# A change to a kernel

A Trainium2 kernel in Tile. Each change is traced through the code before it is run; then its result is given, and at the end why.

## The inputs

From the reference program:

~~~python
D_MODEL = 1024
BATCH = 1
SEQ = 256
DEPTH = 1
MEM_LEN = 256
SSD_HEADS = 16
SSD_HEAD_DIM = 64
SSD_INNER = SSD_HEADS * SSD_HEAD_DIM
SSD_GROUPS = 4
SSD_STATE = 128
SSD_CONV = 4
SSD_CHUNK = 128
SSD_XBC = SSD_INNER + 2 * SSD_GROUPS * SSD_STATE
ATT_HEADS = 16
ATT_HEAD_DIM = 64
ATT_WIDTH = ATT_HEADS * ATT_HEAD_DIM
KV_RANK = 256
IDX_HEADS = 16
IDX_DIM = 64
TOPK_MAX = 256
Q_BLOCK = 128
MEM_HEADS = 4
MEM_HEAD_DIM = D_MODEL // MEM_HEADS
D_FF = 2816
ALPHA = (2.0 * DEPTH) ** 0.25
BETA = (8.0 * DEPTH) ** -0.25
LN_EPS = 1e-5
RMS_EPS = 1e-6
IN_SPLITS = (D_MODEL, D_MODEL, SSD_INNER, SSD_XBC, SSD_HEADS,
             ATT_WIDTH, KV_RANK, IDX_HEADS * IDX_DIM, IDX_DIM, IDX_HEADS)
D_IN = 2 * D_MODEL + SSD_INNER + SSD_XBC + SSD_HEADS + ATT_WIDTH + KV_RANK + IDX_HEADS * IDX_DIM + IDX_DIM + IDX_HEADS
_first_inputs = first_inputs
_narrow_inputs = first_inputs
DEPTH_2 = 2
CHUNK = 64
N_A_LAYERS = DEPTH_2 // 2
N_B_LAYERS = DEPTH_2 - N_A_LAYERS
TOP_K = 2
def setup_inputs(seed=0):
    out = dict(first_inputs(seed))
    for name, value in second_inputs(seed + 1).items():
        if name != "x":
            out[name + "_2"] = value
    for name, value in third_inputs(seed + 2).items():
        if name != "x":
            out[name + "_3"] = value
    return out
def setup_inputs(seed=0):
    import zlib
    import numpy as np
    out = dict(_drawn_inputs(seed))
    spreads = {}
    factors = {'q_norm_a_3': 8.0,
     'k_norm_a_3': 8.0,
     'q_norm_b_3': 8.0,
     'k_norm_cmp_3': 8.0,
     'k_norm_sel_3': 8.0,
     'k_norm_win_3': 8.0,
     'cmp_pos_k_3': 8.0,
     'cmp_pos_v_3': 6.624}
    for name, (base, spread) in spreads.items():
        noise = np.random.default_rng([zlib.crc32(name.encode()), seed]).standard_normal(out[name].shape)
        drawn = base * np.exp(spread * noise) if base else spread * noise
        out[name] = jnp.asarray(drawn.astype(out[name].dtype))
    for name, factor in factors.items():
        out[name] = (out[name] * factor).astype(out[name].dtype)
    return out
~~~

## The kernel

This version passes the check below. Parts that the changes do not touch are left out, as marked.

~~~python
import math
from contextlib import ExitStack
from functools import partial
import numpy as np
import concourse.bass as bass
import concourse.tile as tile
from concourse import mybir
F32 = mybir.dt.float32
F32R = mybir.dt.float32r
I32 = mybir.dt.int32
U8 = mybir.dt.uint8
AF = mybir.ActivationFunctionType
OP = mybir.AluOpType
# ... lines 14 to 18 left out
class K:
    def __init__(self, tc, ctx, inp):
        self.tc, self.nc, self.inp = tc, tc.nc, inp
        pool = lambda name, bufs, **kw: ctx.enter_context(tc.tile_pool(name=name, bufs=bufs, **kw))
        self.raw = pool("raw", 4)
        self.wh = pool("wh", 4)
        self.wl = pool("wl", 4)
        self.big = pool("big", 12)
        self.work = pool("work", 1)
        self.small = pool("small", 3)
        self.const = pool("const", 1)
        self.mm = pool("mm", 3, space=PSUM)
        self.ps = pool("ps", 5, space=PSUM)
        self.consts = {}
        self.mark = None
        self.pend = []
    def const_in(self, name, queue=None):
        if name not in self.consts:
            src = self.inp["c_" + name]
            t = self.const.tile(list(src.shape), F32, name="c_" + name)
            if queue is not None:
                queue.dma_start(t, src)
            else:
                self.load(t, src)
            self.consts[name] = t
        return self.consts[name]
    def u8(self, dtype=F32, name="u8"):
        return self.big.tile([128, 2048], dtype, name=name, tag="u8")
    def act8(self, dtype=F32, name="u8"):
        return self.u8(dtype, name).rearrange("p (c t) -> p c t", c=8)
    def operand(self, name="u8", c=8):
        return self.u8(F32R, name).rearrange("p (t c n) -> p t c n", c=c, n=128)
    def tok(self, name="u8"):
        return self.u8(F32, name).rearrange("p (t d) -> p t d", t=2)
    def w(self, kb, shape=None, dtype=F32, name="w"):
        t = self.work.tile([128, 256 * kb], dtype, name=name, tag=f"w{kb}", bufs={1: 7, 2: 4, 4: 5}[kb])
        if shape is None or len(shape) == 1:
            return t if shape is None else t[:, :shape[0]]
        names = "abcd"[:len(shape)]
        return t[:, :int(np.prod(shape))].rearrange(f"p ({' '.join(names)}) -> p {' '.join(names)}", **dict(zip(names, shape)))
    def bcast(self, src, n, name):
        t = self.w(1 if n <= 256 else 4, [n], F32, name)
        self.load(t, bass.AP(tensor=src.tensor, offset=src.offset, ap=[[0, 128], [1, n]]))
# ... lines 62 to 68 left out
    def split(self, H, L, src):
        self.nc.scalar.copy(H, src)
        self.nc.vector.tensor_tensor(L, src, H, op=OP.subtract)
    def weights(self, w, k0, g, cols):
        segs = cols if isinstance(cols, list) else [cols]
        n = sum(m for _, m in segs)
        raw = self.raw.tile([128, 2048], F32, name="wr")
        rv = raw[:, :g * n].rearrange("p (g n) -> p g n", g=g)
        o = 0
        for c0, m in segs:
            if callable(w):
                self.mark = w(rv[:, :, o:o + m], k0, g, c0, m)
            else:
                src = w[k0 * 128:(k0 + g) * 128, c0:c0 + m].rearrange("(g p) n -> p g n", p=128)
# ... lines 83 to 86 left out
        for j in range(0, g, per):
            m = min(per, g - j)
            H = self.wh.tile([128, 1024], F32R, name="wh")
            L = self.wl.tile([128, 1024], F32R, name="wl")
# ... lines 91 to 94 left out
        todo, self.pend = self.pend, []
# ... lines 96 to 99 left out
        self.pend = [f for f in [f() for f in todo] if callable(f)]
# ... lines 101 to 103 left out
    def linear(self, xs, w, cols, evac, tiles=2, rows=128):
        nc = self.nc
        kn = len(xs)
        for blk in cols:
            segs = blk if isinstance(blk, list) else [blk]
            n = sum(m for _, m in segs)
            sub = [(c, min(512, n - c)) for c in range(0, n, 512)]
            acc = [[self.mm.tile([128, 512], F32, name="mm") for _ in sub] for _ in range(tiles)]
            step = 8 if n <= 256 else min(4, 2048 // n)
            group = 8 if tiles == 2 else step
            starts = [0] + list(range(kn % group or group, kn, group))
            for k0, k1 in zip(starts, starts[1:] + [kn]):
                g = k1 - k0
                ws = []
                for j in range(0, g, step):
                    ws += self.weights(w, k0 + j, min(step, g - j), blk)
                for t in range(tiles):
                    for j in range(g):
                        h, l = (v[:, t, :rows] for v in xs[k0 + j])
                        first, last = k0 + j == 0, k0 + j == kn - 1
                        wh, wl = ws[j]
                        for i, (c, m) in enumerate(sub):
                            p = acc[t][i][:rows, :m]
                            nc.tensor.matmul(p, h, wh[:, c:c + m], start=first, stop=False)
                            nc.tensor.matmul(p, h, wl[:, c:c + m], start=False, stop=False)
                        for i, (c, m) in enumerate(sub):
                            nc.tensor.matmul(acc[t][i][:rows, :m], l, wh[:, c:c + m], start=False, stop=last)
            col = lambda i: segs[i][0] if len(segs) == len(sub) else segs[0][0] + sub[i][0]
            self.evacuate([partial(evac, t, col(i), sub[i][1], acc[t][i][:rows, :sub[i][1]]) for t in range(tiles) for i in range(len(sub))])
    def linear_t(self, xs, w, cols, evac, pairs=False):
        nc = self.nc
        kn = len(xs)
        for blk in cols:
            c0, n = self.extent(blk)
            m = n // 128
            acc = [self.mm.tile([128, 2, 256], F32, name="mm") for _ in range((m + 1) // 2)]
            for k0 in range(0, kn, 4):
                g = min(4, kn - k0)
                ws = self.weights(w, k0, g, blk)
                for i in range(m):
                    s = slice(i * 128, i * 128 + 128)
                    o = acc[i // 2][:, i % 2].rearrange("p (t n) -> p t n", t=2)
                    for j in range(g):
                        h, l = xs[k0 + j]
                        k = k0 + j
                        wh, wl = ws[j]
                        first = k == 0 and i % 2 == 0
# ... lines 151 to 160 left out
    def transpose_split(self, src, t, out, c0, n, pool=None):
        nc = self.nc
        ident = self.const_in("ident")
        for c in range(0, n, 4):
            m = min(4, n - c)
            p = (pool or self.ps).tile([128, 4, 128], F32, name="ps" if pool is None else "mm")
            for j in range(m):
                nc.tensor.transpose(p[:, j], src[:, (c + j) * 128:(c + j + 1) * 128], ident)
            a = c0 + c
            H, L = out
            self.split(H[:, t, a:a + m], L[:, t, a:a + m], p[:, :m])
# ... lines 172 to 190 left out
    def setup(self):
        ident = self.const_in("ident", self.nc.scalar)
        self.mask = self.const.tile([128, 128], F32R, name="mask")
        self.nc.vector.tensor_scalar(self.mask, ident, NEG, None, op0=OP.mult)
        self.mhalf = self.const.tile([128, 1], F32, name="mhalf")
        self.nc.gpsimd.memset(self.mhalf, -0.5)
        one = self.const.tile([128, 1], F32, name="ones")
        self.nc.gpsimd.memset(one, 1.0)
        self.ones = one.to_broadcast([128, 128])
        self.nc.scalar.copy(self.small.tile([128, 1], F32, name="first"), one)
# ... lines 201 to 216 left out
    def residual_norm(self, x, alpha, eps, gb, out):
        nc = self.nc
        st = {}
        def evac(t, c0, n, p):
            if t not in st:
                st[t] = (self.w(4, name="res"), self.small.tile([128, 2, 6], F32, name="bn"))
            r, s = st[t]
            nc.vector.scalar_tensor_tensor(r[:, c0:c0 + n], x[:, t, c0:c0 + n], alpha, p, op0=OP.mult, op1=OP.add)
            nc.vector.bn_stats(s[:, c0 // 512], r[:, c0:c0 + n])
            if c0 + n == D:
                self.normalize(r, s, eps, gb, out[:, t])
        return evac
    def ffn(self, xs, w_in, w_out, hidden, make):
        nc = self.nc
        n = hidden // 128
        tiles = [(self.operand("hh"), self.operand("hl")) for _ in range((n + 7) // 8)]
        for c0 in range(0, hidden, 512):
            w = min(512, hidden - c0)
            sg = self.w(4, [2, 512], name="sg")
            def gate(t, c, m, p):
# ... lines 237 to 243 left out
            if c0 == 0:
                evac = make()
        self.linear(self.pairs(tiles, n), w_out, [(0, 512), (512, 512)], evac)
    def load_rows(self, src, kb, name):
        t = self.w(kb, list(src.shape[1:]), F32, name)
        self.load(t, src)
        return t
# ... lines 251 to 264 left out
    def sigmoid(self, out, x, half=0.5):
# ... lines 266 to 287 left out
def attend64(k, t, q, key, addend, value, finish, more=None):
    nc = k.nc
    ident = k.const_in("ident")
# ... lines 291 to 293 left out
    po = k.ps.tile([128, 8, 64], F32, name="ps")
    for q4 in range(0, 8, 4):
        pp = [k.ps.tile([128, 2, 256], F32, name="ps") for _ in range(2)]
# ... lines 297 to 310 left out
        pt = k.w(4, [4, 2, 128], F32, "pt")
        for s in range(nk):
            tp = k.ps.tile([128, 4, 128], F32, name="ps")
# ... lines 314 to 316 left out
        for i in range(4):
            h = q4 + i
            for s in range(nk):
                nc.tensor.matmul(po[:, h], pt[:, i, s], value(h, s), start=(h == 0 and s == 0), stop=(s == nk - 1),
                                 skip_group_check=True)
# ... lines 322 to 324 left out
def dsa(k, xs, sm, w_in, kv_norm_w, w_uk, w_uv):
    nc = k.nc
    ident = k.const_in("ident")
# ... lines 328 to 339 left out
            p = k.ps.tile([128, 4, 128], F32, name="ps")
# ... lines 341 to 346 left out
    for t in range(2):
        c = sm[:, t, 16:272]
        junk = k.w(1, name="junk")
        ss = k.small.tile([128, 1], F32, name="ss")
        nc.vector.scalar_tensor_tensor(junk, c, 1.0, c, op0=OP.mult, op1=OP.mult, accum_out=ss)
# ... lines 352 to 358 left out
        p = k.ps.tile([128, 2, 256], F32, name="ps")
# ... lines 360 to 369 left out
    def load_uv(dst, k0, g, c0, n):
        h0, nh = c0 // 64, n // 64
        for i in range(g):
            src = w_uv[h0:h0 + nh, (k0 + i) * 128:(k0 + i) * 128 + 128].rearrange("h p d -> p h d")
# ... lines 374 to 380 left out
    for t in range(2):
        ns = 128 * t + 128
        ts = slice(t * 128, t * 128 + 128)
        acc = k.w(1, name="acc")
        for q4 in range(0, 16, 4):
            for odd in range(2):
                p = k.ps.tile([128, 2, 256], F32, name="ps")
# ... lines 388 to 428 left out
    p = k.ps.tile([128, 512], F32, name="ps")
    nc.tensor.transpose(p[:, :80], rows[:80], k.const_in("ident")[:80, :80])
# ... lines 431 to 433 left out
def ssd_conv(k, xs, w_in, cw, xc, half):
    nc = k.nc
    def evac(c0, p):
        c = (c0 - 3072) // 128
        o = xc[half][:, c % 8]
        tap = lambda j: cw[:, 16 * j + c:16 * j + c + 1]
        nc.scalar.activation(o, p, AF.Identity, bias=cw[:, 64 + c:65 + c], scale=tap(3))
        for d in (1, 2, 3):
            nc.vector.scalar_tensor_tensor(o[:, d:], p[:, :256 - d], tap(3 - d), o[:, d:], op0=OP.mult, op1=OP.add)
        k.silu(o, o, 256)
    k.linear_t(xs, w_in, blocks(3072 + half * 1024, 4096 + half * 1024), evac)
def ssd(k, sm, xc, sz, dt_bias, a_log, d_skip, norm_w):
    nc = k.nc
    ident, tri = k.const_in("ident"), k.const_in("tri")
    small = lambda name, shape=(2, 16): k.small.tile([128] + list(shape), F32, name=name, bufs=1)
    dtb, al, ds = small("dtb", (16,)), small("al", (16,)), small("ds", (16,))
    for t, src in ((dtb, dt_bias), (al, a_log), (ds, d_skip)):
        k.load(t, bass.AP(tensor=src.tensor, offset=src.offset, ap=[[0, 128], [1, 16]]))
    raw = small("raw")
# ... lines 453 to 458 left out
    p = k.ps.tile([128, 512], F32, name="ps")
# ... lines 460 to 474 left out
            p = k.ps.tile([128, 4, 128], F32, name="ps")
# ... lines 476 to 489 left out
    p = k.ps.tile([128, 4, 128], F32, name="ps")
# ... lines 491 to 493 left out
    for g in range(0, 4, 2):
        p = k.ps.tile([128, 2, 256], F32, name="ps")
        for i in range(2):
            nc.tensor.matmul(p[:, i], bt[:, g + i], xde[:, 4 * (g + i):4 * (g + i) + 4], start=(i == 0), stop=True,
                             skip_group_check=True)
        nc.any.tensor_copy(st[:, g:g + 2], p)
    for t in range(2):
        ts = slice(t * 128, t * 128 + 128)
        p = k.ps.tile([128, 4, 128], F32, name="ps")
# ... lines 503 to 506 left out
        for g in range(4):
            p = k.ps.tile([128, 4, 128], F32, name="ps")
            for i in range(4):
                h = 4 * g + i
                nc.tensor.matmul(p[:, i], a[:, t, h:h + 1].to_broadcast([128, 128]), tri, start=(i == 0), stop=True,
                                 skip_group_check=True)
# ... lines 513 to 518 left out
            p = k.ps.tile([128, 2, 256], F32, name="ps")
            for i in range(4):
                h = 4 * g + i
                nc.tensor.matmul(p[:, 0, i * 64:i * 64 + 64], m[:, i], xdt[:, t, h * 64:h * 64 + 64], start=(i == 0), stop=True,
                                 skip_group_check=True)
            nc.vector.tensor_tensor(yo, yo, p[:, 0], op=OP.add)
            if t:
                p = k.ps.tile([128, 2, 256], F32, name="ps")
# ... lines 527 to 532 left out
    for t in range(2):
        ss = k.small.tile([128, 4], F32, name="ss4")
        rs = k.small.tile([128, 4], F32, name="rs4")
        for g in range(4):
            o = slice(g * 256, g * 256 + 256)
            nc.vector.tensor_tensor(y[:, t, o], y[:, t, o], sz[:, t, o], op=OP.mult)
            junk = k.w(1, name="junk")
# ... lines 540 to 553 left out
def memory_xattn(k, xs, kt, v, w_mq, w_mo, evac, values):
# ... lines 555 to 561 left out
            p = k.ps.tile([128, 2, 256], F32, name="ps")
# ... lines 563 to 570 left out
    ident = k.const_in("ident")
    sums, pes, pts = ([None] * 4 for _ in range(3))
# ... lines 573 to 579 left out
    def turn(n):
        p = k.ps.tile([128, 2, 2, 128], F32, name="ps")
        for i in range(2):
            for s in range(2):
                nc.tensor.transpose(p[:, i, s], pes[n][:, i, s * 128:s * 128 + 128], ident)
        pts[n] = k.w(4, [2, 2, 128], F32, "pt2")
        nc.any.tensor_copy(pts[n], p)
    def out(n):
        t, h = n // 2, n % 2 * 2
        p = k.mm.tile([128, 2, 256], F32, name="mm")
# ... lines 590 to 608 left out
def hybrid_layer(k, x, a):
# ... lines 610 to 618 left out
    w_in = w("w_in")
# ... lines 620 to 635 left out
    def gated(g):
        def evac(t, c, n, p):
            nc.vector.tensor_tensor(g[:, t, c:c + n], g[:, t, c:c + n], p, op=OP.mult)
# ... lines 639 to 658 left out
def retention(k, xs, w_in, w_out, evac):
# ... lines 660 to 663 left out
    def rotate(out):
        def evac(c, p):
            c = c // 128 % 8
            u, w = k.w(2, [2, 256], F32, "rc"), k.w(2, [2, 256], F32, "rs")
            nc.vector.tensor_tensor(u, p, cos[:, None, :].to_broadcast([128, 2, 256]), op=OP.mult)
            nc.vector.tensor_tensor(w, p, sin[:, None, :].to_broadcast([128, 2, 256]), op=OP.mult)
            nc.vector.tensor_tensor(out[:, c], u[:, 0], w[:, 1], op=OP.subtract)
            nc.vector.tensor_tensor(out[:, c + 1], w[:, 0], u[:, 1], op=OP.add)
# ... lines 672 to 676 left out
    k.linear_t(xs, w_in, blocks(0, 1024), rotate(q), pairs=True)
    k.linear_t(xs, w_in, blocks(1024, 2048), rotate(kk), pairs=True)
    st = k.u8(F32, "rst")[:, :1536].rearrange("p (h n) -> p h n", h=4)
    for h in range(4):
        p = k.ps.tile([128, 512], F32, name="ps")
# ... lines 682 to 688 left out
    def gated(t, c, n, g):
        h = (c - 4096) // 512
        sg = k.w(2, [512], F32, "rg")
        nc.scalar.activation(sg, g, AF.Silu)
        p = k.ps.tile([128, 512], F32, name="ps")
        o = slice(h % 2 * 512, h % 2 * 512 + 512)
# ... lines 695 to 700 left out
        nc.vector.bn_stats(s, p)
# ... lines 702 to 705 left out
        nc.vector.tensor_tensor(y, y, sg, op=OP.mult)
        return lambda: k.transpose_split(y, t, ys[h // 2], h % 2 * 4, 4)
    k.linear(xs, w_in, blocks(4096, 6144), gated)
    k.flush()
    k.linear(k.pairs(ys, 16), w_out, blocks(0, 1024), evac)
def stick_breaking(k, xs, w_kv, w_q, w_out, evac):
    nc = k.nc
    rtri, sneg = (k.load_rows(k.inp["c_" + n], 1, n) for n in ("nrtri", "sneg"))
    spos = k.const_in("spos")
    kt, qt, v = k.act8(F32, "sk"), k.act8(F32, "sq"), k.tok("sv")
    values = lambda c0, c1: k.linear(xs, w_kv, blocks(c0, c1), lambda t, c, n, p: nc.scalar.copy(v[:, t, c - 1024:c - 1024 + n], p))
    values(1024, 1536)
    k.linear_t(xs, w_kv, blocks(0, 1024), lambda c, p: nc.scalar.copy(kt[:, c // 128], p))
# ... lines 719 to 724 left out
    ys = [(k.operand("yh"), k.operand("yl"))]
    s0, s1 = slice(0, 128), slice(128, 256)
    es = [k.u8(F32, "sbe")[:, :4 * 384].rearrange("p (h n) -> p h n", n=384) for _ in range(4)]
    for h in range(16):
        o = slice(64 * (h % 2), 64 * (h % 2) + 64)
        c = h // 2
        p = k.ps.tile([128, 512], F32, name="ps")
        nc.tensor.matmul(p[:, 0:128], kt[o, c, s0], qt[o, c, s1], start=True, stop=True, skip_group_check=True)
        nc.tensor.matmul(p[:, 128:256], kt[o, c, s0], qt[o, c, s0], start=False, stop=True, skip_group_check=True)
        nc.tensor.matmul(p[:, 256:384], kt[o, c, s1], qt[o, c, s1], start=False, stop=True, skip_group_check=True)
# ... lines 735 to 739 left out
        nc.vector.scalar_tensor_tensor(a, z, 0.0, a, op0=OP.max, op1=OP.add)
        d = a[:, 128:384].rearrange("p (m n) -> p m n", m=2)
        nc.vector.tensor_tensor(d, d, spos[:, None, :].to_broadcast([128, 2, 128]), op=OP.mult)
        nc.tensor.matmul(z, rtri, a, start=False, stop=False, skip_group_check=True)
        nc.tensor.matmul(p[:, 0:128], k.nones, a[:, 256:384], start=False, stop=True, skip_group_check=True)
        e = es[h // 4][:, h % 4]
        nc.vector.tensor_tensor(e[:, 128:384].rearrange("p (m n) -> p m n", m=2), p[:, 128:384].rearrange("p (m n) -> p m n", m=2),
                                sneg[:, None, :].to_broadcast([128, 2, 128]), op=OP.add)
        nc.scalar.activation(e[:, 0:128], p[:, 0:128], AF.Exp)
        nc.scalar.activation(e[:, 128:384], e[:, 128:384], AF.Exp)
    values(1536, 2048)
    for h0 in range(0, 16, 4):
        po = k.ps.tile([128, 2, 256], F32, name="ps")
        for h in range(h0, h0 + 4):
            o = slice(64 * (h % 2), 64 * (h % 2) + 64)
            e = es[h // 4][:, h % 4]
            po_h = po[o, (h - h0) // 2]
            hv = slice(h * 64, h * 64 + 64)
            nc.tensor.matmul(po_h[:, s0], v[:, 0, hv], e[:, 128:256], start=(h - h0 < 2), stop=True, skip_group_check=True)
            nc.tensor.matmul(po_h[:, s1], v[:, 0, hv], e[:, 0:128], start=False, stop=False, skip_group_check=True)
            nc.tensor.matmul(po_h[:, s1], v[:, 1, hv], e[:, 256:384], start=False, stop=True, skip_group_check=True)
# ... lines 761 to 793 stand in the diff
    wr = k.w(1, [8, 8], F32, "wr")
    k.load(wr, w_router.rearrange("(c p) e -> p c e", p=128))
    wrh, wrl = k.w(1, [8, 8], F32R, "wrh"), k.w(1, [8, 8], F32R, "wrl")
    k.split(wrh, wrl, wr)
    p = k.ps.tile([128, 512], F32, name="ps")
    pt = p[:8, :256].rearrange("p (t n) -> p t n", t=2)
    for c in range(8):
        h, l = xs[c]
        nc.tensor.matmul(pt, wrh[:, c], h, start=(c == 0), stop=False)
        nc.tensor.matmul(pt, wrl[:, c], h, start=False, stop=False)
        nc.tensor.matmul(pt, wrh[:, c], l, start=False, stop=(c == 7))
    lt = k.w(1, name="lt")
    nc.scalar.copy(lt[:8], p[:8, :256])
    p = k.ps.tile([128, 2, 8], F32, name="ps")
    for t in range(2):
        nc.tensor.transpose(p[:, t], lt[:8, t * 128:t * 128 + 128], ident[:8, :8])
    lg = small("lg")
    nc.vector.tensor_copy(lg, p)
    sel, gate = small("sel"), small("gate")
    a, b = k.w(1, [2, 8, 8], F32, "cmp"), k.w(1, [2, 8, 8], F32, "cmp")
    others = lg[:, :, None, :].to_broadcast([128, 2, 8, 8])
    own = lg[:, :, :, None].to_broadcast([128, 2, 8, 8])
    nc.vector.tensor_tensor(a, others, own, op=OP.is_gt)
    nc.vector.tensor_tensor(b, others, own, op=OP.is_equal)
    nc.vector.tensor_tensor(b, b, low.rearrange("p (a b) -> p a b", a=8)[:, None].to_broadcast([128, 2, 8, 8]), op=OP.mult)
    nc.vector.tensor_tensor(a, a, b, op=OP.add)
    nc.vector.tensor_reduce(sel, a, axis=AX.X, op=OP.add)
    nc.vector.tensor_scalar(sel, sel, 2.0, None, op0=OP.is_lt)
    mx, ss = small("rmx", (2,)), small("rsum", (2,))
    nc.vector.tensor_reduce(mx, lg, axis=AX.X, op=OP.max)
    nc.vector.tensor_tensor(gate, lg, mx[:, :, None].to_broadcast([128, 2, 8]), op=OP.subtract)
    nc.scalar.activation(gate, gate, AF.Exp)
    nc.vector.tensor_tensor(gate, gate, sel, op=OP.mult)
    nc.vector.tensor_reduce(ss, gate, axis=AX.X, op=OP.add)
    nc.vector.reciprocal(ss, ss)
    nc.vector.tensor_tensor(gate, gate, ss[:, :, None].to_broadcast([128, 2, 8]), op=OP.mult)
    p = k.ps.tile([128, 512], F32, name="ps")
    nc.tensor.matmul(p[:, 0:16], tri, sel.rearrange("p t e -> p (t e)"), start=True, stop=True, skip_group_check=True)
    nc.tensor.matmul(p[:, 8:16], k.ones, sel[:, 0], start=False, stop=True, skip_group_check=True)
    nc.tensor.matmul(p[:, 16:32], k.ones, sel.rearrange("p t e -> p (t e)"), start=False, stop=True, skip_group_check=True)
    slot = small("slot")
    nc.vector.scalar_tensor_tensor(slot, sel, -1e4, p[:, 0:16].rearrange("p (t e) -> p t e", t=2), op0=OP.mult, op1=OP.add)
    nc.vector.tensor_scalar(slot, slot, 9999.0, None, op0=OP.add)
    cnt, cnt1 = small("cnt", (8,)), small("cnt1", (8,))
    nc.vector.tensor_copy(cnt1, p[:, 16:24])
# ... lines 839 to 869 stand in the diff
            sg = k.w(4, [2, 512], F32, "sg")
            parts = [k.w(4, [2, 512], F32R, n) for n in ("dh", "dl")]
            def gate(t, c, m, p):
                nc.scalar.activation(sg[:, t], p, AF.Silu)
            def up(t, c, m, p):
                nc.vector.tensor_tensor(sg[:, t], sg[:, t], p, op=OP.mult)
# ... lines 876 to 927 stand in the diff
    nc = k.nc
    w = lambda n: a[n + "_2"]
    alpha = 4.0 ** 0.25
    norm = lambda n, i: k.layer_norm_params(w(n + "_g")[i], w(n + "_b")[i])
    x1 = k.tok("x1")
    retention(k, k.split_tokens(x), w("ret_w_in")[0], w("ret_w_out")[0], k.residual_norm(x, alpha, 1e-5, norm("ln_mix", 0), x1))
    x2 = k.tok("x2")
    k.ffn(k.split_tokens(x1), w("ffn_w_in")[0], w("ffn_w_out")[0], 2816,
          lambda: k.residual_norm(x1, alpha, 1e-5, norm("ln_ffn", 0), x2))
    x3 = k.tok("x3")
    stick_breaking(k, k.split_tokens(x2), w("sb_w_kv"), w("sb_w_q")[0], w("sb_w_out")[0],
                   k.residual_norm(x2, alpha, 1e-5, norm("ln_mix", 1), x3))
    y = k.tok("moe_y")
    for t in range(2):
        nc.scalar.mul(y[:, t], x3[:, t], alpha)
    later = []
    stats = moe(k, x3, k.split_tokens(x3), w("moe_w_router")[0], w("moe_w_in")[0], w("moe_w_out")[0], y,
        lambda: later.extend((norm("ln_ffn", 1), third_params(k, a))))
# ... lines 946 to 948 left out
    for t in range(2):
        k.normalize(y[:, t], stats[:, t], 1e-5, gb, x4[:, t])
        each(t)
    return x4, params, entry
def bias_rows(k, rel_bias):
# ... lines 954 to 958 left out
    k.load(hot[:33], k.inp["c_buckets"])
    p = k.ps.tile([128, 512], F32, name="ps")
# ... lines 961 to 964 left out
    nc.scalar.dma_start(dram.rearrange("p h n -> h p n"), row[:16, None, :].to_broadcast([16, 128, 384]))
    return dram
def windows(k, kv2, pc):
# ... lines 968 to 970 left out
    for m in range(16):
        nc.vector.tensor_scalar(win[:, m, :, :15], kv2[:, :, 2 * m:2 * m + 225:16], pc[:, m:m + 1], None, op0=OP.add)
    parts = k.w(4, [2, 16, 32], F32R, "wins")
    k.split(parts[:, 0], parts[:, 1], win.rearrange("p m g c -> p m (g c)"))
    return [(parts[:, 0, m:m + 1], parts[:, 1, m:m + 1]) for m in range(16)]
def compress(k, xs, w1, w2):
    nc = k.nc
    hid = k.w(1, name="hid")
    k.linear(xs, w1, [(0, 256)], lambda t, c, n, p: nc.scalar.activation(hid[:32], p, AF.Gelu_apprx_tanh), tiles=1, rows=32)
    ht = k.small.tile([128, 2, 32], F32, name="ht")
    p = k.ps.tile([128, 2, 32], F32, name="ps")
    for c in range(2):
        nc.tensor.transpose(p[:, c], hid[:32, c * 128:c * 128 + 128], k.const_in("ident")[:32, :32])
# ... lines 984 to 987 left out
def third_params(k, a):
# ... lines 989 to 991 left out
    for i, n in enumerate(("q_norm_a", "k_norm_a", "q_norm_b", "k_norm_sel", "k_norm_win")):
        k.load(gr[i:i + 1], bass.AP(tensor=w(n).tensor, offset=w(n).offset, ap=[[0, 1], [0, 2], [1, 64]]))
    p = k.ps.tile([128, 512], F32, name="ps")
    nc.tensor.transpose(p[:, :5], gr[:5].rearrange("p a b -> p (a b)"), k.const_in("ident")[:5, :5])
# ... lines 996 to 1000 left out
    for n in ("cmp_pos_k", "cmp_pos_v"):
        pr = k.w(1, [128], F32, "pr")
        k.load(pr[:16], w(n).rearrange("(m l) d -> m (l d)", l=2))
        p = k.ps.tile([128, 512], F32, name="ps")
        nc.tensor.transpose(p[:, :16], pr[:16], k.const_in("ident")[:16, :16])
        pos.append(k.small.tile([128, 16], F32, name=n, bufs=1))
        nc.vector.tensor_copy(pos[-1], p[:, :16])
    return k.bcast(w("norm_w"), D, "nw"), gains, pos
def third_entry(k, x, nw):
    nc = k.nc
    h = k.tok("h")
    parts = (k.operand("xh"), k.operand("xl"))
    ss, rs, half = (k.small.tile([128, 2], F32, name=n, bufs=1) for n in ("xss", "xrs", "xhalf"))
# ... lines 1014 to 1020 left out
def third_block(k, x, a, rows, params, entry, out):
    nc = k.nc
    w = lambda n: a[n + "_3"][0]
    ident = k.const_in("ident")
    w_in = w("w_in")
# ... lines 1026 to 1035 left out
        p = k.ps.tile([128, 4, 128], F32, name="ps")
# ... lines 1037 to 1040 left out
    def normed(dst, gain):
        def evac(t, c, m, p):
            n = k.w(2, [512], F32, "hn")
            nc.scalar.activation(n, p, AF.Copy, scale=rms[t])
            rs = inv_norm(t, p, 8)
            def rest():
                v = n.rearrange("p (h d) -> p h d", d=64)
                nc.vector.tensor_tensor(v, v, rs[:, :, None].to_broadcast([128, 8, 64]), op=OP.mult)
                to_features(n, dst, t, gain)
            return rest
# ... lines 1051 to 1055 left out
    def twice(t, p, o, dst, gain=None):
# ... lines 1057 to 1065 left out
            q = k.ps.tile([128, 2, 128], F32, name="ps")
# ... lines 1067 to 1092 left out
    p = k.ps.tile([128, 512], F32, name="ps")
# ... lines 1094 to 1096 left out
    k.load(gc, bass.AP(tensor=w("k_norm_cmp").tensor, offset=w("k_norm_cmp").offset, ap=[[0, 128], [1, 64]]))
# ... lines 1098 to 1104 left out
    p = k.ps.tile([128, 512], F32, name="ps")
# ... lines 1106 to 1115 left out
    for g in range(2):
        p = k.ps.tile([128, 64], F32, name="ps")
        for i in range(4):
            for c in range(2):
                nc.tensor.matmul(p[32 * i:32 * i + 16], ht[:, c, 16 * g:16 * g + 16], w2[:, c], start=(c == 0), stop=(c == 1),
                                 tile_position=(0, 32 * i))
# ... lines 1122 to 1127 left out
    for t in range(2):
        ts = slice(t * 128, t * 128 + 128)
        yb = y[:, t, 512:1024].rearrange("p (h d) -> p h d", h=8)
        gate = gb[:, t].rearrange("p (h c) -> p h c", c=3)
        pp = [k.ps.tile([128, 4, 16], F32, name="ps") for _ in range(2)]
# ... lines 1133 to 1137 left out
        ok = valid[:, t * 32:t * 32 + 15][:, None, :].to_broadcast([128, 8, 15])
        no = valid[:, t * 32 + 16:t * 32 + 31][:, None, :].to_broadcast([128, 4, 15])
        sc = pc[:, :, :15]
        for i in range(2):
            nc.vector.tensor_tensor(pc[:, i::2, :15], pp[i][:, :, :15], no, op=OP.add)
        mx = k.small.tile([128, 8], F32, name="mx8")
        nc.vector.tensor_reduce(mx, sc, axis=AX.X, op=OP.max)
        nc.vector.tensor_tensor(sc, sc, mx[:, :, None].to_broadcast([128, 8, 15]), op=OP.subtract)
        nc.scalar.activation(sc, sc, AF.Exp)
        sums = k.small.tile([128, 8], F32, name="sums")
        nc.vector.tensor_reduce(sums, sc, axis=AX.X, op=OP.add)
        nc.vector.reciprocal(sums, sums)
        nc.vector.tensor_tensor(sums, sums, gate[:, :, 0], op=OP.mult)
        nc.vector.tensor_tensor(sc, sc, ok, op=OP.mult)
        p = k.ps.tile([128, 2, 128], F32, name="ps")
        for g in range(2):
            nc.tensor.transpose(p[:, g], pc[:, 4 * g:4 * g + 4].rearrange("p a b -> p (a b)"), ident)
        pt = k.w(1, [2, 128], F32, "pct")
        nc.vector.tensor_copy(pt, p)
        p = k.ps.tile([128, 2, 256], F32, name="ps")
        for g in range(2):
            nc.tensor.matmul(p[:, g], pt[:, g], vb[:, g].rearrange("p a b -> p (a b)"), start=(g == 0), stop=True, skip_group_check=True)
        nc.vector.tensor_tensor(yb, p.rearrange("p g (h d) -> p (g h) d", d=64), sums[:, :, None].to_broadcast([128, 8, 64]), op=OP.mult)
    for t in range(2):
# ... lines 1162 to 1164 left out
        gate = gb[:, t].rearrange("p (h c) -> p h c", c=3)
        add = lambda j: lambda h: bias[j][:, h, 256 - ns:]
        def finish_a(po, ri):
            nc.vector.tensor_tensor(ya, po, ri[:, :, None].to_broadcast([128, 8, 64]), op=OP.mult)
        def finish_b(c):
            def finish(po, ri):
                nc.vector.tensor_tensor(ri, ri, gate[:, :, c], op=OP.mult)
                u = k.w(2, [8, 64], F32, "ob")
                nc.vector.tensor_tensor(u, po, ri[:, :, None].to_broadcast([128, 8, 64]), op=OP.mult)
                nc.vector.tensor_tensor(yb, yb, u, op=OP.add)
            return finish
        half = lambda h_: slice(64 * (h_ % 2), 64 * (h_ % 2) + 64)
        attend64(k, t, qka[:, 0:4], lambda h_: qka[half(h_), 4 + h_ // 2], add(0), lambda h_, s: vt[:, s, h_ * 64:h_ * 64 + 64], finish_a)
        for c in (1, 2):
            attend64(k, t, qkb[:, 0:4], lambda h_: qkb[half(h_), 2 + 2 * c + h_ // 4], add(1),
                     lambda h_, s: vt[:, s, 384 + 128 * c + h_ // 4 * 64:384 + 128 * c + h_ // 4 * 64 + 64], finish_b(c))
    k.linear(xs, w_in, [(3352, 512)], lambda t, c, n, p: k.silu(zs[:, t, 512:1024], p, 512, rms[t], hrms[t]))
    gm = [k.tok("gm") for _ in range(2)]
    k.linear(xs, w_in, blocks(3864, 5912), lambda t, c, n, p: k.sigmoid(gm[(c - 3864) // 1024][:, t, (c - 3864) % 1024:(c - 3864) % 1024 + n], p, hrms[t]))
# ... lines 1184 to 1186 left out
    def gated(g):
        def evac(t, c, n, p):
            nc.vector.tensor_tensor(g[:, t, c:c + n], g[:, t, c:c + n], p, op=OP.mult)
        return evac
    k.linear(ys[:4], w("w_branch_a"), blocks(0, 1024), gated(gm[0]))
    k.linear(ys[4:], w("w_branch_b"), blocks(0, 1024), gated(gm[1]))
    for t in range(2):
        nc.vector.tensor_tensor(gm[0][:, t], gm[0][:, t], gm[1][:, t], op=OP.add)
    def last(t, c, n, p):
        o = k.w(2, [512], F32, "out")
        nc.vector.tensor_tensor(o[:, :n], x[:, t, c:c + n], p, op=OP.add)
        nc.sync.dma_start(out[t * 128:t * 128 + 128, c:c + n], o[:, :n])
    k.linear(k.split_tokens(gm[0]), w("w_out"), blocks(0, 1024), last)
def constants():
    i = np.arange(128)
    p = i[:, None]
    j = np.arange(256)[None, :]
    c = {
# ... lines 1205 to 1211 stand in the diff
        "nrtri": -1.0 * (p >= i[None, :]),
        "sneg": np.where(p < i[None, :], 0.0, NEG),
        "spos": p < i[None, :],
    }
    d = 255 - np.arange(384)
    n = np.maximum(d, 0)
    large = 16 + (np.log(np.maximum(n, 16).astype(np.float32) / np.float32(16)) / np.float32(math.log(64.0)) * np.float32(16)).astype(np.int32)
    bucket = np.where(n < 16, n, np.minimum(large, 31))
    c["buckets"] = np.concatenate([(bucket[None, :] == np.arange(32)[:, None]) & (d >= 0)[None, :], np.where(d >= 0, 0.0, NEG)[None, :]])
    inv = (1.0 / (np.float32(10000.0) ** (np.arange(0, 256, 2, dtype=np.float32) / np.float32(256)))).astype(np.float32)
    ang = (np.arange(256, dtype=np.float32)[None, :] * inv[:, None]).astype(np.float32)
    c["cos"], c["sin"] = np.cos(ang), np.sin(ang)
    m, n = np.arange(256)[:, None], np.arange(256)[None, :]
    seen = n // 64 >= m // 64
    lg = np.log(1.0 - 2.0 ** (-5.0 - np.arange(4)))[:, None, None]
    dec = np.exp(lg * np.abs(n - m)) * seen / 16.0
    c["decay"] = np.concatenate([dec[:, :128], dec[:, 128:, 128:]], axis=2).transpose(1, 0, 2)
    return {n: np.ascontiguousarray(v, dtype=np.float32) for n, v in c.items()}
_INS = """x mem ffn1_w_in ffn1_w_out ln1_g ln1_b w_in conv_w conv_b dt_bias a_log d_skip ssd_norm_w kv_norm_w w_uk w_uv
w_proj_ssd w_proj_att w_out ln2_g ln2_b w_mq w_mkv w_mo ln3_g ln3_b ffn2_w_in ffn2_w_out ln4_g ln4_b ret_w_in_2 ret_w_out_2
sb_w_kv_2 sb_w_q_2 sb_w_out_2 ln_mix_g_2 ln_mix_b_2 ln_ffn_g_2 ln_ffn_b_2 ffn_w_in_2 ffn_w_out_2 moe_w_router_2 moe_w_in_2
moe_w_out_2 norm_w_3 w_in_3 q_norm_a_3 k_norm_a_3 q_norm_b_3 k_norm_cmp_3 k_norm_sel_3 k_norm_win_3 cmp_pos_k_3 cmp_w1_k_3
cmp_w2_k_3 cmp_pos_v_3 cmp_w1_v_3 cmp_w2_v_3 rel_bias_3 w_branch_a_3 w_branch_b_3 w_out_3""".split()
# ... lines 1235 to 1245 left out
def kernel(**inputs):
# ... lines 1247 to 1249 left out
    arrays = {n: np.ascontiguousarray(inputs[n]) for n in _INS}
# ... lines 1251 to 1257 left out
~~~

## The check

Each version is built for the chip and then run in the instruction-level simulator with its race detector on. The run must end, and the outputs must be finite and agree with the reference within bounds. A version can fail by a data race, a semaphore race, a deadlock, NaN or inf, wrong values, a read of memory that it has not written, or a refusal by the build. The simulator fills memory that was never written with NaN and refuses most reads of bytes that still belong to an earlier tile. Tile gives a tile its slot at its first write; tiles of one tag take their slots in the order in which the code first writes them, while other ready work may be reordered; a deadlock over slots is found when the kernel is built.

## Change 1, to the kernel above

~~~diff
--- before.py
+++ after.py
@@ -761,33 +761,76 @@
         c = slice(h0 // 2, h0 // 2 + 2)
         k.split(ys[0][0][:, :, c], ys[0][1][:, :, c], po.rearrange("p c (t n) -> p t c n", t=2))
     k.linear(k.pairs(ys, 8), w_out, blocks(0, 1024), evac)
-def expert(k, xg, w_in, w_out, hidden, evac, first=None, midway=None):
-    nc = k.nc
+CAP = 96
+def expert(k, xg, o, w_in, w_out, hidden, evac, first=None, midway=None):
+    nc = k.nc
+    ident = k.const_in("ident")
+    groups = CAP // 32
     n = hidden // 128
-    hs = []
-    for i in range(0, n, 16):
-        hs.append(tuple(k.operand(m, 16) for m in ("eh", "el")))
+    hs = [k.u8(F32, "eh")[:, :16 * CAP].rearrange("p (c t) -> p c t", c=16) for _ in range(2)]
+    half = 12 if first else 16
+    hidden_units = lambda c, m=1: hs[c >= half][:, c - half * (c >= half):c - half * (c >= half) + m]
     if first:
-        first(hs[0])
-    for c0 in range(512 if first else 0, hidden, 512):
-        sg = k.w(2, [512], F32, "esg")
-        def gate_up(t, c, m, p):
-            if c < hidden:
-                nc.scalar.activation(sg, p, AF.Silu)
-            else:
-                nc.vector.tensor_tensor(sg, sg, p, op=OP.mult)
-                a = c0 // 128
-                k.transpose_split(sg, 0, hs[a // 16], a % 16, 4)
-        k.linear(xg, w_in, [[(c0, 512), (hidden + c0, 512)]], gate_up, tiles=1)
-        if midway and c0 == 512:
+        first(hidden_units(0, 4))
+    banks = [0]
+    def accumulators():
+        banks[0] += 1
+        if banks[0] % 2:
+            return [k.mm.tile([128, 512], F32, name="mm") for _ in range(groups)]
+        return [k.ps.tile([128, 512], F32, name="ps") for _ in range(groups)]
+    def turn(g, h, c0, sub):
+        m = sub // 128
+        p = k.ps.tile([128, m, 64], F32, name="ps")
+        for c in range(m):
+            nc.tensor.transpose(p[:, c], h[0:64, c * 128:c * 128 + 128], ident[0:64, 0:64])
+        dst = hidden_units(c0 // 128, 2 * m)[:, :, g * 32:g * 32 + 32].rearrange("p (s c) t -> p c s t", s=2)
+        nc.vector.tensor_copy(dst, p.rearrange("p c (s t) -> p c s t", s=2))
+    pend = []
+    starts = list(range(512 if first else 0, hidden, 1024))
+    for c0 in starts:
+        w = min(1024, hidden - c0)
+        sub = w // 2
+        acc = accumulators()
+        for c in range(8):
+            raw = k.raw.tile([128, 2048], F32, name="wr")[:, :2 * w].rearrange("p (g n) -> p g n", g=2)
+            src = w_in[c * 128:c * 128 + 128].rearrange("p (g n) -> p g n", g=2)[:, :, c0:c0 + w]
+            k.mark = nc.sync.dma_start(raw, src)
+            for g in range(groups):
+                for j in range(4):
+                    nc.tensor.matmul(acc[g][32 * j:32 * j + 32, :sub], xg[:, c, o + 32 * g:o + 32 * g + 32],
+                                     raw[:, j // 2, j % 2 * sub:j % 2 * sub + sub], start=(c == 0), stop=(c == 7),
+                                     tile_position=(0, 32 * j), skip_group_check=True)
+            if c == 3:
+                for f in pend:
+                    f()
+                pend = []
+        for g in range(groups):
+            h = k.wl.tile([128, 1024], F32, name="wl")[:, :512]
+            nc.scalar.activation(h[64:128, :sub], acc[g][0:64, :sub], AF.Silu)
+            nc.vector.tensor_tensor(h[0:64, :sub], h[64:128, :sub], acc[g][64:128, :sub], op=OP.mult)
+            pend.append(partial(turn, g, h, c0, sub))
+        if midway and c0 == starts[1]:
             midway()
-    k.linear([tuple(v[:, :, c % 16] for v in hs[c // 16]) for c in range(n)], w_out, [(0, 512), (512, 512)],
-             lambda t, c, m, p: evac(c, m, p), tiles=1)
+    acc = accumulators()
+    for i in range(0, n, 2):
+        raw = k.raw.tile([128, 2048], F32, name="wr").rearrange("p (g n) -> p g n", g=2)
+        k.mark = nc.sync.dma_start(raw, w_out[i * 128:i * 128 + 256].rearrange("(g p) n -> p g n", p=128))
+        for g in range(groups):
+            for j in range(4):
+                c = i + j // 2
+                nc.tensor.matmul(acc[g][32 * j:32 * j + 32], hidden_units(c)[:, 0, 32 * g:32 * g + 32],
+                                 raw[:, j // 2, j % 2 * 512:j % 2 * 512 + 512], start=(i == 0), stop=(i == n - 2),
+                                 tile_position=(0, 32 * j), skip_group_check=True)
+        if i == 6:
+            for f in pend:
+                f()
+    for g in range(groups):
+        evac(g, acc[g])
 def moe(k, x, xs, w_router, w_in, w_out, y, before_rest):
     nc = k.nc
     tc = k.tc
     ident, tri = k.const_in("ident"), k.const_in("tri")
-    iota = k.load_rows(k.inp["c_iota"], 1, "iota")
+    iota = k.load_rows(k.inp["c_iota"], 2, "iota")
     low = k.load_rows(k.inp["c_low"], 1, "low")
     hidden = w_out.shape[1]
     small = lambda name, shape=(2, 8), dtype=F32: k.small.tile([128] + list(shape), dtype, name=name, bufs=1)
@@ -839,31 +882,32 @@
     nc.vector.tensor_tensor(cnt, cnt1, p[:, 24:32], op=OP.add)
     over = small("over", (1,))
     nc.vector.tensor_reduce(over, cnt, axis=AX.X, op=OP.max)
-    more = small("more", (1,), I32)
-    nc.vector.tensor_scalar(more, over, 128.5, 8.0, op0=OP.is_gt, op1=OP.mult)
+    more = small("more", (2,), I32)
+    for i in range(2):
+        nc.vector.tensor_scalar(more[:, i:i + 1], over, CAP * (i + 1) + 0.5, 8.0, op0=OP.is_gt, op1=OP.mult)
     xt = [k.u8(F32R, n).rearrange("p (t d) -> p t d", t=2) for n in ("xth", "xtl")]
     for t in range(2):
         k.split(xt[0][:, t], xt[1][:, t], x[:, t])
     def pick(P, o, col, off):
         for t in range(2):
-            nc.vector.tensor_scalar(P[:, t, o:o + 128], iota[:, off:off + 128], col(t), None, op0=OP.is_equal)
+            nc.vector.tensor_scalar(P[:, t, o:o + CAP], iota[:, off:off + CAP], col(t), None, op0=OP.is_equal)
     def gather(P, n):
-        xg = [k.act8(F32R, m) for m in ("xgh", "xgl")]
-        for c in range(8):
+        xg = k.u8(F32, "xg")[:, :8 * n].rearrange("p (c n) -> p c n", c=8)
+        for c in range(0, 8, 2):
             p = k.ps.tile([128, 2, 256], F32, name="ps")
-            for i in range(2):
-                for t in range(2):
-                    nc.tensor.matmul(p[:, i, :n], xt[i][:, t, c * 128:c * 128 + 128], P[:, t, :n],
-                                     start=(i == 0 and t == 0), stop=(t == 1), skip_group_check=True)
-            nc.scalar.copy(xg[0][:, c, :n], p[:, 0, :n])
-            nc.vector.tensor_copy(xg[1][:, c, :n], p[:, 1, :n])
+            for j in range(2):
+                for i in range(2):
+                    for t in range(2):
+                        nc.tensor.matmul(p[:, j, :n], xt[i][:, t, (c + j) * 128:(c + j) * 128 + 128], P[:, t, :n],
+                                         start=(i + j + t == 0), stop=(i + t == 2), skip_group_check=True)
+            nc.scalar.copy(xg[:, c:c + 2], p[:, :, :n])
         return xg
     def back(P, o):
         pt = k.w(1, [2, 128], F32R, "pback")
         p = k.ps.tile([128, 2, 128], F32, name="ps")
         for t in range(2):
-            nc.tensor.transpose(p[:, t], P[:, t, o:o + 128].bitcast(F32), ident)
-        nc.any.tensor_copy(pt, p)
+            nc.tensor.transpose(p[:CAP, t], P[:, t, o:o + CAP].bitcast(F32), ident)
+        nc.any.tensor_copy(pt[:CAP], p[:CAP])
         return pt
     def dense(P, w):
         def first(h):
@@ -876,52 +920,63 @@
                 k.split(parts[0][:, t], parts[1][:, t], sg[:, t])
             k.linear(xs, w, [(0, 512)], gate)
             k.linear(xs, w, [(hidden, 512)], up)
-            for i in range(2):
-                p = k.ps.tile([128, 4, 128], F32, name="ps")
-                for c in range(4):
+            p = k.ps.tile([128, 4, CAP], F32, name="ps")
+            for c in range(4):
+                for i in range(2):
                     for t in range(2):
-                        nc.tensor.matmul(p[:, c], parts[i][:, t, c * 128:c * 128 + 128], P[:, t, 0:128],
-                                         start=(c == 0 and t == 0), stop=(t == 1), skip_group_check=True)
-                (nc.vector.tensor_copy if i else nc.scalar.copy)(h[i][:, 0, 0:4], p)
+                        nc.tensor.matmul(p[:, c], parts[i][:, t, c * 128:c * 128 + 128], P[:, t, 0:CAP],
+                                         start=(c + i + t == 0), stop=(i + t == 2), skip_group_check=True)
+            nc.scalar.copy(h[:, 0:4], p)
         return first
     stats = small("mstats", (2, 2, 6))
     def run(xg, o, wi, wo, pt, g, last, first=None, midway=None):
-        def evac(c, m, p):
-            f = k.w(4, [2, 512], F32R, "f")
-            k.split(f[:, 0], f[:, 1], p)
+        made = []
+        def evac(i, p):
+            if not made:
+                made.append(k.w(4, [2, 512], F32, "res"))
+            res = made[0]
+            odd = k.wh.tile([128, 1024], F32, name="wh")[:, :512]
+            nc.scalar.copy(odd[:64], p[64:128])
+            for c in range(2):
+                nc.vector.tensor_tensor(res[32 * i:32 * i + 32, c], odd[32 * c:32 * c + 32], p[32 * c:32 * c + 32], op=OP.add)
+        expert(k, xg, o, wi, wo, hidden, evac, first, midway)
+        f = [v.tile([128, 1024], F32R, name=m).rearrange("p (c n) -> p c n", c=2) for v, m in ((k.wh, "wh"), (k.wl, "wl"))]
+        k.split(f[0][:CAP], f[1][:CAP], made[0][:CAP])
+        for c in range(2):
             for t in range(2):
                 q = k.ps.tile([128, 512], F32, name="ps")
                 for i in range(2):
-                    nc.tensor.matmul(q, pt[:, t], f[:, i], start=(i == 0), stop=(i == 1))
-                nc.vector.scalar_tensor_tensor(y[:, t, c:c + m], q, g(t), y[:, t, c:c + m], op0=OP.mult, op1=OP.add)
+                    nc.tensor.matmul(q, pt[:CAP, t], f[i][:CAP, c], start=(i == 0), stop=(i == 1))
+                o = slice(c * 512, c * 512 + 512)
+                nc.vector.scalar_tensor_tensor(y[:, t, o], q, g(t), y[:, t, o], op0=OP.mult, op1=OP.add)
                 if last:
-                    nc.vector.bn_stats(stats[:, t, c // 512], y[:, t, c:c + m])
-        expert(k, [tuple(v[:, c:c + 1, o:o + 128] for v in xg) for c in range(8)], wi, wo, hidden, evac, first, midway)
+                    nc.vector.bn_stats(stats[:, t, c], y[:, t, o])
     def pair(e0):
-        P = k.w(2, [2, 256], F32R, "P")
+        P = k.w(2, [2, 2 * CAP], F32R, "P")
         for i in range(2):
-            pick(P, i * 128, lambda t: slot[:, t, e0 + i:e0 + i + 1], 0)
-        return P, gather(P, 256), [back(P, i * 128) for i in range(2)]
+            pick(P, i * CAP, lambda t: slot[:, t, e0 + i:e0 + i + 1], 0)
+        return P, gather(P, 2 * CAP), [back(P, i * CAP) for i in range(2)]
     pairs = [pair(0)]
     for e in range(8):
         P, xg, pts = pairs[-1]
         i = e % 2
-        run(xg, i * 128, w_in[e], w_out[e], pts[i], lambda t: gate[:, t, e:e + 1], e == 7, None if e else dense(P, w_in[e]),
+        run(xg, i * CAP, w_in[e], w_out[e], pts[i], lambda t: gate[:, t, e:e + 1], e == 7, None if e else dense(P, w_in[e]),
             (lambda: pairs.append(pair(e + 1))) if i and e < 7 else None)
     before_rest()
-    k.mark = None
-    n = nc.values_load(more[0:1, 0:1], min_val=0, max_val=8)
-    with tc.For_i(0, n, 1) as e:
-        one = k.small.tile([128, 8], F32, name="one")
-        nc.sync.dma_start(one, k.inp["c_ident"][bass.ds(e, 1), 0:8].to_broadcast([128, 8]))
-        col, junk = k.small.tile([128, 2, 2], F32, name="ecol"), k.small.tile([128, 8], F32, name="ejunk")
-        for t in range(2):
-            for i, m in enumerate((slot, gate)):
-                nc.vector.scalar_tensor_tensor(junk, m[:, t], 1.0, one, op0=OP.mult, op1=OP.mult, accum_out=col[:, t, i:i + 1])
-        P = k.w(2, [2, 256], F32R, "P")
-        pick(P, 0, lambda t: col[:, t, 0:1], 128)
-        run(gather(P, 128), 0, w_in[bass.ds(e, 1)].rearrange("e d h -> (e d) h"), w_out[bass.ds(e, 1)].rearrange("e d h -> (e d) h"),
-            back(P, 0), lambda t: col[:, t, 1:2], True)
+    for r in range(2):
+        k.mark = None
+        n = nc.values_load(more[0:1, r:r + 1], min_val=0, max_val=8)
+        with tc.For_i(0, n, 1) as e:
+            one = k.small.tile([128, 8], F32, name="one")
+            nc.sync.dma_start(one, k.inp["c_ident"][bass.ds(e, 1), 0:8].to_broadcast([128, 8]))
+            col, junk = k.small.tile([128, 2, 2], F32, name="ecol"), k.small.tile([128, 8], F32, name="ejunk")
+            for t in range(2):
+                for i, m in enumerate((slot, gate)):
+                    nc.vector.scalar_tensor_tensor(junk, m[:, t], 1.0, one, op0=OP.mult, op1=OP.mult, accum_out=col[:, t, i:i + 1])
+            P = k.w(2, [2, 2 * CAP], F32R, "P")
+            pick(P, 0, lambda t: col[:, t, 0:1], CAP * (r + 1))
+            run(gather(P, CAP), 0, w_in[bass.ds(e, 1)].rearrange("e d h -> (e d) h"), w_out[bass.ds(e, 1)].rearrange("e d h -> (e d) h"),
+                back(P, 0), lambda t: col[:, t, 1:2], True)
     k.mark = None
     return stats
 def second_block(k, x, a):
@@ -1205,7 +1260,7 @@
         "ident": np.eye(128),
         "tri": p <= i[None, :],
         "alibi": (j - p - 128.0)[:, None, :] * (2.0 ** (-8.0 * (np.arange(16) + 1) / 16))[None, :, None],
-        "iota": np.tile(j, (128, 1)),
+        "iota": np.tile(np.arange(288)[None, :], (128, 1)),
         "cvalid": np.concatenate([np.concatenate([ok, np.zeros((128, 1)), np.where(ok > 0, 0.0, NEG), np.zeros((128, 1))], axis=1)
                                   for ok in (((np.arange(15)[None, :] * 16 + 31) <= p + 128 * t) * 1.0 for t in range(2))], axis=1),
         "low": np.tile((np.arange(8)[None, :] < np.arange(8)[:, None]).reshape(1, 64), (128, 1)),
~~~

### Trace

1. The hunks, in order.
 - `expert`: slots cut to 96 (three groups of 32). `hs` becomes two "u8" tiles. Accumulators alternate between pools mm (3 banks) and ps (5 banks). Weights go as F32 straight from "wr" tiles with `tile_position=(0, 32 * j)`. `h` uses tag "wl"; `turn` uses ps.
 - `moe` head: `iota` moves from tag w1 to w2, with 288 columns.
 - `more` gains a second column; `pick`, `gather` and `back` use CAP; `xg` is one "u8" tile.
 - `dense`: one ps bank, writing `h[:, 0:4]`.
 - `run`: `evac` adds quadrants into "res" (w4); `f` comes from wh and wl. `pair` uses CAP.
 - The overflow loop runs twice, r = 0 and 1.
 - `constants`: iota becomes 0..287.

2. Does the `hs` indexing fit? The value of `hidden` is not printed. The old loop, with steps of 512 and both column segments 512 wide, implies a multiple of 512. Try 3584 (n = 28). With `first`, half = 12 and starts are 512, 1536, 2560, covering chunks 4–11 (tile 0), 12–19 and 20–27 (tile 1, positions 0–7 and 8–15). Without it, half = 16 and starts are 0, 1024, 2048, 3072, the last with w = 512, sub = 256, covering chunks 24–27 at positions 8–11. No block straddles the tiles. Smaller multiples fit too; 4096 would overrun tile 1 under `first`. That size rests on an unseen shape, though the constant 12 matches 3584 exactly.

3. Gate and up layout. For j = 0..3 the matmul writes `acc[g][32 * j:32 * j + 32, :sub]` from `raw[:, j // 2, j % 2 * sub...]`: partitions 0–31 gate first half, 32–63 gate second half, 64–95 and 96–127 up. `h[64:128]` takes silu of 0–63; `h[0:64]` is that times `acc[g][64:128]`, so half and role agree. `turn` transposes [64,128] to [128,64], columns s*32+t, and `"p (s c) t -> p c s t"` puts it at chunk c0/128 + s*m + c. For c0 = 0, m = 4, s = 1, c = 2 that is chunk 6, input columns 768–895: right.

4. Do four starts in one bank clear each other? The Trainium skill's PSUM page makes the zero region the bank times the quadrants written. Each j writes its own quadrant, and `start=(c == 0)` happens once per quadrant. All four use row tile 0, and the TensorE material lets different column tiles share a bank on disjoint partitions. At most 512 fp32 columns fill a bank. Closed.

5. Operand legality. Silu reads PSUM partitions 0–63 and writes SBUF 64–127. The product has one SBUF input and one PSUM input, so the VectorE hazard of two SBUF inputs in different quadrants does not arise. In `evac`, `odd[32c]` is SBUF and `p[32c]` PSUM, and the output starts at 32*i: 0, 32 or 64. `turn`'s copies are partition plus three free dims. GpSimd touches no PSUM here. K = 64 for the transposes and K = 96 for `pt[:CAP, t]` start at partition 0.

6. Can PSUM slots lock? Expert 0: mm, ps, mm, then down in ps. Others: mm, ps, mm, ps, then down in mm. While three ps banks accumulate, the `turn` calls at c == 3 take ps tiles. Two banks remain; each turn's tile is freed by its VectorE copy, which depends only on an `h` already computed. The third turn reuses the first one's bank. Block 4's ps accumulators follow block 2's, whose readers are earlier. Midway runs after block 2's evacuations, so `gather` needs only banks those reads free. In expert 0, `i == 6` runs three turns beside three ps accumulators: two banks again suffice. Then `q` follows `evac` in code. No cycle.

7. Can "wl" lock with 4 slots? Block 1 takes three `h`; block 2's three come after block 1's turns at c == 3. The last block's three wait for i == 6, and `f[1]` is written after that. On "wh", three `odd` and one `f[0]`, each `odd` ending at its additions. "wr" has four, each ending at its matmuls.

8. Are hidden chunks read before they are written? In the down loop i = 0 reads chunks 0–1, i = 6 reads 6–7, then the last block's turns write chunks 20–27 or 24–27, read at i = 20 or 24 onward. Every earlier block was turned at c == 3 of the next. With `first`, chunks 0–3 come from `dense`. `pend` is not emptied at i == 6, but the test is met once and the list is local. With the smaller hidden sizes of step 2 the last block still lies beyond chunk 7. Every chunk read has a writer.

9. Down layout: c = i + j//2 and column half j%2, so partition 32j holds even chunks for j = 0, 1 and odd chunks for j = 2, 3. `odd[:64]` copies 64–127; `res[32*i, c]` adds 32c and 64 + 32c. Groups 0, 1, 2 fill partitions 0–95, and only `[:CAP]` is read by the split and matmuls. Nothing unwritten is used.

10. `gather`: p is [128,2,256] with n = 192 or 96. Start is only at i = j = t = 0, clearing the bank; j = 1's first matmul finds clear bits and overwrites; high and low parts add. The copy of `p[:, :, :n]` reads only written columns. `xg` needs 8*192 = 1536 of 2048. In `dense`, c + i + t == 0 gives one start, 384 columns, same reasoning. `back` writes and reads `[:CAP]` only.

11. SBUF tags. w2 has four slots: iota stays beside P, and "esg" is gone. w1 loses iota; up to three "pback" stay beside short-lived tiles. w4: `before_rest` holds wide broadcasts, at least "nw" and, by the names, the norm pair, beside one "res" in place of the former "f". "u8": x3, y, xs pair, xt pair, xg, hs pair, next xg make 10 of 12, fewer than before. Whether omitted code reads `c_iota` at 256 columns cannot be seen; its visible reader is updated.

12. Overflow. Slots run to at most 255. The thresholds are 96.5 and 192.5, offsets 96 and 192, and `iota[:, 192:288]` stays inside 288. A token is picked once across the three ranges; unselected slots are near 9999. `one` is written by the DMA before its readers in each trip, and `k.mark = None` precedes each loop. `y` and `stats` are updated in place, so the last update stands. `o` in `run` is reassigned only after `expert` used it.

13. Weight loads: `raw` halves are columns c0 and hidden + c0 of rows 128c, matching the gate and up halves. F32 stationary and F32 moving agree in dtype; F32R pairs stay F32R with F32R. A PSUM read and the next accumulation are ordered by tile release.

14. Weighing: no fault was reached. The remaining exposure is the unseen hidden size, the w2 and w4 counts in omitted code, and the builder's view of 96-row operands. The riskiest new access is the down product's read of the last chunks, closed by `if i == 6:` running the turns before i reaches those chunks. The forecast is a pass.

Verdict before the run: it passes the check (chance of passing: 80 in 100).

### Result

The version passed the check. It also gave the right result on a Trainium2 chip.

## Why change 1 passed

A near version deadlocked:

~~~text
DeadlockException: Deadlock detected!
Tile res_18995 (needed by I-18163, BassTileLoopBlock from kernel.py::969) is waiting for a slot of tag 'w4' of pool 'work' (bufs=5); only 3 of that tag's slots are held (by ln_b_18121, ln_g_18119, nw_18147), but this control-flow block can't start until as many are free as its body uses.
If the tiles on a line above must be live at the same time, raise bufs= for their tag or give some of them another tag.
  line 1309, in kernel: with tile.TileContext(nc) as tc:
~~~

From that version to this one:

~~~diff
--- before.py
+++ after.py
@@ -941,5 +941,5 @@
                 nc.vector.tensor_tensor(res[32 * i:32 * i + 32, c], odd[32 * c:32 * c + 32], p[32 * c:32 * c + 32], op=OP.add)
         expert(k, xg, o, wi, wo, hidden, evac, first, midway)
-        f = [k.w(4, [2, 512], F32R, m) for m in ("fh", "fl")]
+        f = [v.tile([128, 1024], F32R, name=m).rearrange("p (c n) -> p c n", c=2) for v, m in ((k.wh, "wh"), (k.wl, "wl"))]
         k.split(f[0][:CAP], f[1][:CAP], made[0][:CAP])
         for c in range(2):
~~~

The place where the near version broke is the "w4" tag (`4: 5` in `w`, so five slots). `before_rest()` runs ahead of the overflow loops, and the near version's message shows three slots still held there: `ln_b`, `ln_g` and `nw`. That leaves two. The message also gives the deciding rule: a control-flow block "can't start until as many are free as its body uses".

In the near version the body of `tc.For_i(0, n, 1)` makes one "res" through `made.append(k.w(4, [2, 512], F32, "res"))`. It then makes "fh" and "fl" through `k.w(4, [2, 512], F32R, m)`, and both are written from `made[0]`. All three are live together, so three are needed against two free. The message names `res` as the waiting tile.

This version takes `f` from `k.wh` and `k.wl`, leaving only "res" in "w4": one needed, two free. Within one trip those four-slot pools then serve three `odd` and one `f[0]` on "wh", and `h` tiles followed by `f[1]` on "wl"; each `h` is released by its `turn`, and the last turns run at `if i == 6:`, ahead of `f[1]`. In the earlier kernel the body's "w4" use was a single `f` per `evac` call.

The trace in hindsight. Step 11 carries the deciding count: three broadcasts "beside one "res"" is four of five "w4" slots, and step 7 covers where `f` went. Neither applied the whole-body rule for the loop, which only the message prints, and step 14 left the w4 count open; the pass settles that it fits.

Step 8 has a false side claim: "With the smaller hidden sizes of step 2 the last block still lies beyond chunk 7." With `first` and hidden 1536, `starts` is [512], so its last block is chunks 4–11, and chunk 4 is read at i = 4, before `if i == 6:`. At 3584 the stated 20–27 and 24–27 are right.

Step 2 inferred 3584 from an unprinted shape. The pass settles that the real size fits, and the chip result covers the 96-row operands.

To carry over. When a change adds tiles inside a `tc.For_i` body to a tag some of whose slots are held across the loop's start by tiles that the body does not use, count those slots plus as many as its whole body uses, and compare with `bufs`; here 3 held plus 3 exceeded 5, while 3 plus 1 fitted.
